# A change to a kernel

A Trainium2 kernel in raw Bass. Each change is traced through the code before it is run; then its result is given, and at the end why.

## The inputs

From the reference program:

~~~python
D_MODEL = 1024
BATCH = 1
SEQ = 128
DEPTH = 2
DEC_BATCH = 1
DEC_SEQ = 1024
PAST_LEN = 128
GRID_W = 64
HEAD_DIM = 64
ROPE_PAIRS = HEAD_DIM // 4
ROPE_THETA = 10000.0
Q_BLOCK = 128
EPS = 1e-6
DA_HEADS = 4
DA_VDIM = 2 * HEAD_DIM
DA_QK_W = DA_HEADS * 2 * HEAD_DIM
DA_W = DA_HEADS * DA_VDIM
ML_HEADS = 4
ML_DIM = 128
ML_W = ML_HEADS * ML_DIM
ML_CHUNK = 128
N_GATES = 2 * 2 * ML_HEADS
EVEN_WIDTHS = (DA_QK_W, DA_QK_W, DA_W, ML_W, ML_W, ML_W, ML_W, N_GATES)
EVEN_IN = 2 * DA_QK_W + DA_W + 4 * ML_W + N_GATES
MIX_W = DA_W + ML_W
GQA_Q_HEADS = 16
GQA_KV_HEADS = 4
GQA_GROUP = GQA_Q_HEADS // GQA_KV_HEADS
ODD_WIDTHS = (GQA_Q_HEADS * HEAD_DIM, GQA_KV_HEADS * HEAD_DIM, GQA_KV_HEADS * HEAD_DIM)
ODD_IN = (GQA_Q_HEADS + 2 * GQA_KV_HEADS) * HEAD_DIM
D_FF = -(-8 * D_MODEL // (3 * 256)) * 256
N_EVEN = (DEPTH + 1) // 2
N_ODD = DEPTH // 2
F32 = jnp.float32
kernel_name = 'hybrid_flow_diffattn_mlstm_gqa_step'
~~~

The reference program's inputs, by name, type and shape:

~~~text
x_prompt: float32 [1, 128, 1024]
x_sample: float32 [1, 1024, 1024]
c: float32 [1, 1024]
cache_da_k: float32 [1, 1, 128, 4, 2, 64]
cache_da_v: float32 [1, 1, 128, 4, 128]
state_mlstm_C: float32 [1, 1, 2, 4, 128, 128]
state_mlstm_n: float32 [1, 1, 2, 4, 128]
state_mlstm_m: float32 [1, 1, 2, 4]
cache_gqa_k: float32 [1, 1, 128, 4, 64]
cache_gqa_v: float32 [1, 1, 128, 4, 64]
c_ctx: float32 [1024]
norm1: float32 [2, 1024]
norm2: float32 [2, 1024]
w_mod: float32 [2, 1024, 6144]
b_mod: float32 [2, 6144]
w_in_even: float32 [1, 1024, 3600]
b_gate_even: float32 [1, 2, 2, 4]
qk_gain_even: float32 [1, 2, 2, 64]
lam_even: float32 [1, 4, 64]
da_norm_even: float32 [1, 128]
ml_norm_even: float32 [1, 128]
w_out_even: float32 [1, 1024, 1024]
w_in_odd: float32 [1, 1024, 1536]
qk_gain_odd: float32 [1, 2, 64]
w_out_odd: float32 [1, 1024, 1024]
w_ffn_in: float32 [2, 1024, 5632]
w_ffn_out: float32 [2, 2816, 1024]
~~~

## The kernel

This version passes the check below. Parts that the changes do not touch are left out, as marked.

~~~python
from contextlib import ExitStack
import numpy as np
import concourse.bass as bass
from concourse import mybir
F32 = mybir.dt.float32
F32R = mybir.dt.float32r
ACT = mybir.ActivationFunctionType
ALU = mybir.AluOpType
AX = mybir.AxisListType
P = 128
D = 1024
KB = D // P
NT = 9
# ... lines 14 to 25 left out
ML_D = 128
AUG = ML_D + 1
# ... lines 28 to 39 left out
class Link:
    def __init__(self, eng, sem, base=0):
        self.eng, self.sem, self.base, self.n = eng, sem, base, 0
    def __call__(self, ins):
        ins.then_inc(self.sem, 1)
        self.n += 1
        self.eng.wait_ge(self.sem, self.base + self.n)
class Program:
# ... lines 48 to 90 left out
    def load_parameters(self):
# ... lines 92 to 94 left out
        with ExitStack() as s:
# ... lines 96 to 98 left out
            with nc.Block() as block:
# ... lines 100 to 109 left out
                def _(dve):
# ... lines 111 to 113 left out
                    link(nc.vector.tensor_reduce(dots[:], prod[:], AX.X, ALU.add))
# ... lines 115 to 117 left out
                    link(nc.vector.tensor_scalar(self.map_weight[:, 1:2], self.map_weight[:, 1:2], -LAM_INIT, None, ALU.add))
# ... lines 119 to 123 left out
    def modulation(self):
# ... lines 125 to 130 left out
        with ExitStack() as s:
# ... lines 132 to 139 left out
            def over_chunks(eng, body):
                for layer in range(2):
                    for c in range(2):
                        body(layer, c, c, layer > 0)
                    with eng.Fori(1, MOD_CHUNKS // 2) as r:
                        for c in range(2):
                            body(layer, r * 2 + c, c, True)
            with nc.Block() as block:
                @block.sync
                def _(sync):
                    def body(layer, c, parity, again):
                        for h in range(2):
                            n = (layer * MOD_CHUNKS + c) * 2 + h
                            slot = 2 * parity + h
                            if again:
                                sync.wait_ge(w_lo_done, n - 3)
                            sync.dma_start(raw[:, slot], w_mod[layer, c, h]).then_inc(loaded[slot], 16)
# ... lines 157 to 159 left out
                    def body(layer, c, parity, again):
                        chunk = layer * MOD_CHUNKS + c
                        for h in range(2):
                            slot = 2 * parity + h
                            act.wait_ge(loaded[slot], (c - parity) * 8 + (layer * (MOD_CHUNKS // 2) + 1) * 16)
                            if again:
                                act.wait_ge(product, chunk - 1)
                            nc.scalar.activation(hi[:, slot], raw[:, slot], ACT.Copy).then_inc(w_hi_done, 1)
                    over_chunks(act, body)
                @block.vector
                def _(dve):
# ... lines 171 to 174 left out
                    def body(layer, c, parity, again):
                        chunk = layer * MOD_CHUNKS + c
                        for h in range(2):
                            slot = 2 * parity + h
                            dve.wait_ge(w_hi_done, chunk * 2 + h + 1)
                            nc.vector.tensor_tensor(lo[:, slot], raw[:, slot], hi[:, slot].bitcast(F32), ALU.subtract).then_inc(w_lo_done, 1)
                        if not (isinstance(c, int) and c == 0):
                            read_row(chunk - 1, 1 - parity, again)
# ... lines 183 to 187 left out
                    for layer in range(2):
                        for c in range(2):
                            body(layer, c, c, layer > 0)
                        with dve.Fori(1, MOD_CHUNKS // 2) as r:
# ... lines 192 to 197 left out
                        link(nc.vector.tensor_tensor(mod[:], acc[:, :, 0:2], bias[:, :, None].broadcast_to([P, 48, 2]), ALU.add))
                        nc.vector.tensor_tensor(mod[:], acc[:, :, 2:4], mod[:], ALU.add).then_inc(acc_read, 1)
                        dve.wait_ge(acc_read, layer + 1)
                        for which, name in ((0, "norm1"), (1, "norm2")):
                            gain = self.par(name)[:, layer * KB:(layer + 1) * KB]
                            scale = mod[:, 24 * which + 8:24 * which + 16, :]
                            link(nc.vector.scalar_tensor_tensor(out=self.norm_scale[layer][which][:], in0=scale, scalar=1.0,
                                                                in1=gain[:, :, None].broadcast_to([P, KB, 2]),
                                                                op0=ALU.add, op1=ALU.mult))
                @block.tensor
                def _(pe):
                    pe.wait_ge(split, 2)
                    def turn(chunk, c, parity):
# ... lines 211 to 215 left out
                    def body(layer, c, parity, again):
                        chunk = layer * MOD_CHUNKS + c
                        if again:
                            pe.wait_ge(row_read, chunk - 1)
                        for k in range(KB):
                            if k % 4 == 0:
                                pe.wait_ge(w_lo_done, chunk * 2 + k // 4 + 1)
                            slot, cols = 2 * parity + k // 4, slice((k % 4) * 512, (k % 4 + 1) * 512)
                            for part in ((hi, lo) if k == 0 else (lo, hi)):
                                if part is hi:
                                    mm = nc.tensor.matmul(rbank[:, parity], cond[:, k], hi[:, slot, cols], start=(k == 0), stop=(k == KB - 1))
                                else:
                                    nc.tensor.matmul(rbank[0:2, parity], cond[:, k, 0:2], lo[:, slot, cols], start=False, stop=False,
                                                     skip_group_check=True)
                        mm.then_inc(product, 1)
                        if not (isinstance(c, int) and c == 0):
                            turn(chunk - 1, c - 1, 1 - parity)
                    for layer in range(2):
# ... lines 234 to 237 left out
                        with pe.Fori(1, MOD_CHUNKS // 2) as r:
                            for c in range(2):
                                body(layer, r * 2 + c, c, True)
                        turn((layer + 1) * MOD_CHUNKS - 1, MOD_CHUNKS - 1, 1)
    def norm(self, layer, which):
# ... lines 243 to 245 left out
        first = layer == 0 and which == 0
# ... lines 247 to 249 left out
        loaded = [self.sem(f"x_loaded{t}") for t in range(NT)] if first else []
# ... lines 251 to 255 left out
        with ExitStack() as s:
# ... lines 257 to 261 left out
            with nc.Block() as block:
                @block.sync
                def _(sync):
                    if first:
# ... lines 266 to 271 left out
                def _(act):
                    for t in range(NT):
                        if first:
# ... lines 275 to 288 left out
                def _(dve):
                    dve.wait_ge(squared, NT)
                    nc.vector.tensor_scalar(ss[:], ss[:], 1.0 / D, EPS, ALU.mult, ALU.add).then_inc(rms, 1)
# ... lines 292 to 332 left out
    def project(self, weights, chunks, out=None, residual=None, normed=()):
# ... lines 334 to 344 left out
        def over_chunks(eng, body):
# ... lines 346 to 348 left out
            if chunks // 2 > 1:
                with eng.Fori(1, chunks // 2) as i:
# ... lines 351 to 354 left out
        with ExitStack() as s:
# ... lines 356 to 367 left out
            with nc.Block() as block:
                @block.sync
                def _(sync):
# ... lines 371 to 374 left out
                    if residual is not None:
                        src = self.t["x"] if residual["first"] else self.t["x_kept"]
                        sync.dma_start(self.x[:], src).then_inc(x_back, 16)
                    def body(c, parity, again):
                        last = isinstance(c, int) and c == chunks - 1
                        if not last:
                            for h in range(2):
                                unit = h + 3 - RAW
                                if isinstance(c, int) and c * 2 + unit <= 2:
                                    sync.wait_ge(first_lo, unit)
                                else:
                                    sync.wait_ge(lo_done, (c - 1) * 2 + unit)
                                sync.dma_start(raw[:, h % RAW], weights[c + 1, h]).then_inc(raw_loaded[h % RAW], 16)
                        if out is not None:
                            for t in range(NT):
                                if not (isinstance(c, int) and c < len(normed)):
                                    sync.wait_ge(tile_read, c * NT + t + 1)
                                elif t == 0:
                                    sync.wait_ge(gained, c * NT + 1)
                                else:
                                    sync.wait_ge(roped, c * NL + t)
                                sync.dma_start(out[c, t], ob[:, t]).then_inc(stored[t], 16)
# ... lines 397 to 401 left out
                def _(act):
# ... lines 403 to 408 left out
                    def body(c, parity, again):
                        fixed = isinstance(c, int)
                        if not (fixed and c == chunks - 1):
                            high(c + 1, 1 - parity, not (fixed and c == 0))
                        if fixed and c < len(normed):
                            w = normed[c][0] * HD
                            for t in range(NT):
                                n = c * NT + t
                                act.wait_ge(tile_read, n + 1)
                                if n >= 2:
                                    act.wait_ge(summed, n - 1)
                                nc.scalar.activation(sq[:, n % 2, 0:w], ob[:, t, 0:w], ACT.Square).then_inc(squared, 1)
# ... lines 421 to 423 left out
                def _(pool):
# ... lines 425 to 435 left out
                    def body(c, parity, again):
                        fixed = isinstance(c, int)
                        if not (fixed and c == chunks - 1):
                            low(c + 1, 1 - parity)
                        if fixed and c < len(normed):
                            for t in range(NT):
                                n, heads = c * NT + t, normed[c][0]
                                pool.wait_ge(summed, n + 1)
                                pool.tensor_tensor(rstd[:, n % 2, 0:heads], ss[:, n % 2, 0:heads], self.minus_half[:, 0:heads],
                                                   ALU.pow).then_inc(powed, 1)
                                if t > 0:
                                    gain(c, t - 1)
                            gain(c, NT - 1)
                    over_chunks(pool, body)
                @block.tensor
                def _(pe):
# ... lines 452 to 461 left out
                    def weights_made(c, h):
                        if isinstance(c, int) and c == 0:
# ... lines 464 to 466 left out
                    def body(c, parity, again):
                        def rhs(k):
                            cols = slice((k % 4) * 512, (k % 4 + 1) * 512)
                            return hi[:, parity, k // 4, cols], lo[:, parity, k // 4, cols]
                        for t in range(NT):
                            if t >= 3:
                                pe.wait_ge(tile_read, c * NT + t - 2)
                            elif not (isinstance(c, int) and c == 0):
                                pe.wait_ge(tile_read, c * NT + (t - 2))
                            mm = tile(bank[:, t % 3], t, rhs,
                                      (lambda h: weights_made(c, h)) if t == 0 else None)
                            mm.then_inc(tile_done, 1)
                    over_chunks(pe, body)
                @block.vector
                def _(dve):
# ... lines 482 to 491 left out
                    def sum_squares(c, t):
                        n, heads = c * NT + t, normed[c][0]
                        dve.wait_ge(squared, n + 1)
                        link(nc.vector.tensor_reduce(total[:, 0:heads], sq[:, n % 2, 0:heads * HD].rearrange("p (h d) -> p h d", d=HD),
                                                     AX.X, ALU.add))
                        nc.vector.tensor_scalar(ss[:, n % 2, 0:heads], total[:, 0:heads], 1.0 / HD, EPS, ALU.mult, ALU.add).then_inc(summed, 1)
# ... lines 498 to 503 left out
                    def rotary(c, t):
# ... lines 505 to 519 left out
                        nc.vector.tensor_tensor(x[:, 1], d, e, ALU.add).then_inc(roped, 1)
                    def body(c, parity, again):
                        fresh = isinstance(c, int) and c == 0
                        if isinstance(c, int) and c < len(normed):
# ... lines 524 to 533 left out
                        for t in range(NT):
# ... lines 535 to 537 left out
                            else:
# ... lines 539 to 545 left out
                                nc.vector.tensor_tensor(self.x[:, t, cols], self.x[:, t, cols], ob[:, slot],
                                                        ALU.add).then_inc(gated, 1)
                    over_chunks(dve, body)
    def feed_forward(self, layer, gate_rows):
# ... lines 550 to 559 left out
        def over_groups(eng, body):
            body(0, True, False)
            with eng.Fori(1, GROUPS - 1) as g:
                body(g, False, False)
            body(GROUPS - 1, False, True)
        with ExitStack() as s:
# ... lines 566 to 576 left out
            with nc.Block() as block:
                @block.sync
                def _(sync):
# ... lines 580 to 583 left out
                    def body(g, first, last):
                        for j, (u, nxt) in enumerate(TURN[:2] if last else TURN):
                            sync.wait_ge(lo_done, g * UNITS + (4 + j - RAW + 1))
                            sync.dma_start(raw[:, (4 + j) % RAW], w[layer, g + nxt, u]).then_inc(loaded[(4 + j) % RAW], 16)
# ... lines 588 to 594 left out
                def _(act):
# ... lines 596 to 600 left out
                    def body(g, first, last):
                        def turn(j):
                            u, nxt = TURN[j]
                            if nxt:
                                act.wait_ge(up_sum if u % 2 else gate_sum, g * 2 + u // 2 + 1)
                            elif not first:
                                act.wait_ge(y_sum, g * 18)
                            make(g * (UNITS // RAW) + (4 + j) // RAW + 1, (4 + j) % RAW, u)
                        turn(0)
                        turn(1)
                        for b in range(2):
                            act.wait_ge(gate_sum, g * 2 + b + 1)
                            for n in range(NC3):
                                m = 3 * b + n
                                if m >= NC3 or not first:
                                    act.wait_ge(vec, g * 18 + 3 * (m - NC3) + 3)
                                nc.scalar.activation(sg[:, n], gbank[:, n, 0:TC], ACT.Silu).then_inc(silu_done, 1)
                            if not last:
                                turn(2 + 2 * b)
                                turn(3 + 2 * b)
                    over_groups(act, body)
                @block.gpsimd
                def _(pool):
# ... lines 624 to 626 left out
                    def add(g, m):
                        t, half = m // 2, m % 2
                        pool.wait_ge(y_read, g * 18 + m + 1)
                        cols = slice(half * 512, (half + 1) * 512)
                        pool.tensor_tensor(self.x[:, t, cols], self.x[:, t, cols], y[:, m % YB], ALU.add).then_inc(added, 1)
                    for u in range(4):
                        make(u + 1, u % RAW, u)
                    def body(g, first, last):
                        for j, (u, nxt) in enumerate(TURN[:2] if last else TURN):
                            make(g * UNITS + 4 + j + 1, (4 + j) % RAW, u)
                        for m in range(18):
                            if not first:
                                pool.wait_ge(added, g * 18 + m - 17)
                            add(g, m)
                    over_groups(pool, body)
                @block.tensor
                def _(pe):
# ... lines 644 to 660 left out
                    def body(g, first, last):
                        for b in range(2):
                            if b == 1:
                                gate(g, 1, False)
                            fresh = first and b == 0
                            mm = hidden(ubank, 2 * b + 1, g * UNITS + 2 * b + 2, None if fresh else (vec, g * 18 + 9 * b - 2))
                            mm.then_inc(up_sum, 1)
                        if not last:
                            gate(g + 1, 0, False)
                        pe.wait_ge(vec, g * 18 + 18)
                        pe.wait_ge(lo_done, g * UNITS + 6)
                        for m in range(18):
                            t, half = m // 2, m % 2
                            cols = slice(half * 512, (half + 1) * 512)
                            mine = slice(t * P, (t + 1) * P)
                            if m >= 2 or not first:
                                pe.wait_ge(y_read, g * 18 + m - 1)
                            for b in range(2):
                                nc.tensor.matmul(ybank[:, half], hid_hi[:, b, mine], hi[:, 4 + b, cols], start=(b == 0), stop=False)
                                nc.tensor.matmul(ybank[:, half], hid_hi[:, b, mine], lo[:, 4 + b, cols], start=False, stop=False)
                                mm = nc.tensor.matmul(ybank[:, half], hid_lo[:, b, mine], hi[:, 4 + b, cols], start=False, stop=(b == 1))
                            mm.then_inc(y_sum, 1)
# ... lines 683 to 685 left out
                def _(dve):
                    def body(g, first, last):
                        for b in range(2):
                            for n in range(NC3):
                                m = 3 * b + n
                                cols = slice(n * TC, (n + 1) * TC)
                                dve.wait_ge(up_sum, g * 2 + b + 1)
                                dve.wait_ge(silu_done, g * 6 + m + 1)
                                nc.vector.tensor_tensor(sg[:, n], sg[:, n], ubank[:, n, 0:TC], ALU.mult).then_inc(vec, 1)
                                dve.wait_ge(vec, g * 18 + 3 * m + 1)
                                nc.vector.tensor_copy(hid_hi[:, b, cols], sg[:, n]).then_inc(vec, 1)
                                dve.wait_ge(vec, g * 18 + 3 * m + 2)
                                nc.vector.tensor_tensor(hid_lo[:, b, cols], sg[:, n], hid_hi[:, b, cols].bitcast(F32),
                                                        ALU.subtract).then_inc(vec, 1)
                        for m in range(18):
                            t, half = m // 2, m % 2
                            dve.wait_ge(y_sum, g * 18 + m + 1)
                            if m >= YB or not first:
                                dve.wait_ge(added, g * 18 + m - YB + 1)
                            nc.vector.tensor_tensor(y[:, m % YB], ybank[:, half], gate_rows[:, 0 if t == 0 else 1, half * 512:half * 512 + 512],
                                                    ALU.mult).then_inc(y_read, 1)
# ... lines 707 to 795 left out
    def differential_queries(self, src, keys, values):
# ... lines 797 to 817 left out
        def step_units(t, h, kind):
# ... lines 819 to 827 left out
            else:
                nxt = None if kind == "last" else Unit(t + 1, 0, False)
            return x, back(x), back(back(x)), nxt
        def over_steps(eng, step):
# ... lines 832 to 835 left out
            with eng.Fori(2, NL) as t:
                for h in range(M):
                    step(*step_units(t, h, "latent"))
            for h in range(M):
                step(*step_units(NL, h, "last"))
            step(None, Unit(NL, M - 1, False), Unit(NL, M - 2, False), None)
            step(None, None, Unit(NL, M - 1, False), None)
        with ExitStack() as s2:
# ... lines 844 to 868 left out
            with nc.Block() as block:
                @block.sync
                def _(sync):
                    def load(t, h):
                        heads = src[0, t] if isinstance(t, int) else src[0, bass.ds(t, 1)].rearrange("a p x -> p (a x)")
# ... lines 874 to 878 left out
                    with sync.Fori(1, NT) as t:
# ... lines 880 to 883 left out
                def _(pool):
                    def row_sum(x, m):
# ... lines 886 to 891 left out
                        else:
                            base = x.s + 3 * m
                            pool.tensor_tensor(sum_, parts[:, 0:1], parts[:, 1:2], ALU.add).then_inc(summed, 1)
                            pool.wait_ge(summed, base + 1)
                            pool.tensor_tensor(sum_, sum_, parts[:, 2:3], ALU.add).then_inc(summed, 1)
# ... lines 897 to 921 left out
                def _(pe):
# ... lines 923 to 942 left out
                    def turn(v, i):
# ... lines 944 to 972 left out
                    def score_chunks(x, first, end, nxt):
                        if x is None:
                            return
                        for n in range(first, end):
# ... lines 977 to 980 left out
                    def step(x, v, w, nxt):
                        half = x.chunks if x is not None else 0
                        score_chunks(x, 1, half + 1, nxt)
                        turn(w, 2)
# ... lines 985 to 992 left out
                        turn(v, 0)
                        turn(v, 1)
# ... lines 995 to 1003 left out
                def _(act):
# ... lines 1005 to 1031 left out
                    def tile_hi(t):
                        act.wait_ge(on_turned, t + 1)
                        cols = slice(t * P, (t + 1) * P) if isinstance(t, int) else bass.ds(t * P, P)
# ... lines 1035 to 1053 left out
                def _(dve):
# ... lines 1055 to 1073 left out
                    def mix(v):
# ... lines 1075 to 1077 left out
                        nc.vector.scalar_tensor_tensor(out=first_map[:, v.slot, cols], in0=second_map[:, cols], scalar=total[:, v.slot, 1:2],
                                                       in1=first_map[:, v.slot, cols], op0=ALU.mult, op1=ALU.add).then_inc(mixed, 1)
# ... lines 1080 to 1086 left out
                    def take_output(w):
# ... lines 1088 to 1090 left out
                        nc.vector.tensor_tensor(on[:, w.h], obank[:, 0:P], low_part[:], ALU.add).then_inc(o_read, 1)
                    def mean_squares(t):
                        dve.wait_ge(squared, t + 1)
                        nc.vector.tensor_reduce(st[:, 0], on2[:], AX.X, ALU.add).then_inc(o_reduced, 1)
                        dve.wait_ge(o_reduced, t + 1)
                        nc.vector.tensor_scalar(st[:, 1], st[:, 0], 1.0 / P, EPS, ALU.mult, ALU.add).then_inc(averaged, 1)
                    def tile_lo(t):
                        dve.wait_ge(on_hi, t + 1)
                        cols = slice(t * P, (t + 1) * P) if isinstance(t, int) else bass.ds(t * P, P)
# ... lines 1100 to 1122 left out
    def grouped_queries(self, src, keys, values):
# ... lines 1124 to 1145 left out
        def step_units(t, g, kind):
# ... lines 1147 to 1155 left out
            else:
                nxt = None if kind == "last" else Unit(t + 1, 0, False)
            return x, back(x), back(back(x)), nxt
        def over_steps(eng, step):
# ... lines 1160 to 1163 left out
            with eng.Fori(2, NL) as t:
                for g in range(M):
                    step(*step_units(t, g, "latent"))
            for g in range(M):
                step(*step_units(NL, g, "last"))
            step(None, Unit(NL, M - 1, False), Unit(NL, M - 2, False), None)
            step(None, None, Unit(NL, M - 1, False), None)
        with ExitStack() as s2:
# ... lines 1172 to 1188 left out
            with nc.Block() as block:
                @block.sync
                def _(sync):
                    def load(t, g):
                        heads = src[g // 2, t] if isinstance(t, int) else src[g // 2, bass.ds(t, 1)].rearrange("a p x -> p (a x)")
# ... lines 1194 to 1198 left out
                    with sync.Fori(1, NT) as t:
# ... lines 1200 to 1203 left out
                def _(pool):
                    def scale(x, m):
# ... lines 1206 to 1211 left out
                        else:
                            pool.tensor_tensor(sum_, parts[:, 0:1], parts[:, 1:2], ALU.add).then_inc(summed, 1)
                            pool.wait_ge(summed, x.sums + (3 * m + 1))
                            pool.tensor_tensor(sum_, sum_, parts[:, 2:3], ALU.add).then_inc(summed, 1)
# ... lines 1216 to 1219 left out
                    def split_output(w):
                        pool.wait_ge(o_read, w.n + 1)
                        cols = slice(w.t * P, (w.t + 1) * P) if isinstance(w.t, int) else bass.ds(w.t * P, P)
# ... lines 1223 to 1234 left out
                def _(pe):
# ... lines 1236 to 1258 left out
                    def turn(v, i, nxt):
# ... lines 1260 to 1288 left out
                    def step(x, v, w, nxt):
                        turn(w, 4, None)
                        next_scores(x, 0, 0, nxt)
                        turn(w, 5, None)
# ... lines 1293 to 1295 left out
                        turn(w, 6, None)
                        product(w, 2)
                        next_scores(x, 0, 2, nxt)
                        turn(w, 7, None)
                        next_scores(x, 1, 0, nxt)
                        product(w, 3)
                        turn(w, 8, None)
# ... lines 1303 to 1308 left out
                        turn(v, 0, nxt)
                        next_scores(x, 2, 0, nxt)
                        turn(v, 1, None)
# ... lines 1312 to 1315 left out
                        turn(v, 2, None)
                        next_scores(x, 3, 0, nxt)
                        product(w, 8)
                        turn(v, 3, None)
# ... lines 1320 to 1375 left out
                def _(dve):
# ... lines 1377 to 1404 left out
                    def take_output(w):
# ... lines 1406 to 1408 left out
                        nc.vector.tensor_tensor(oT[0:HD], obank[0:HD, 0:M:2], low_part[:, 0:M:2], ALU.add)
                        nc.vector.tensor_tensor(oT[HD:P], obank[0:HD, 1:M:2], low_part[:, 1:M:2], ALU.add).then_inc(o_read, 1)
# ... lines 1411 to 1427 left out
    def mlstm_gates(self):
# ... lines 1429 to 1434 left out
        with ExitStack() as s:
# ... lines 1436 to 1448 left out
            with nc.Block() as block:
                @block.vector
                def _(dve):
# ... lines 1452 to 1461 left out
                    link(nc.vector.tensor_scalar(chunks(gi[:]), gb[0:R, :, 0:TC], bias[0:R, 0:1], None, ALU.add))
                    link(nc.vector.tensor_copy(chunks(gf[:]), gb[64:64 + R, :, 0:TC]))
                    link(nc.vector.tensor_scalar(gf[:], gf[:], bias[0:R, 1:2], None, ALU.add))
# ... lines 1465 to 1470 left out
                    for p, step in sets:
                        link(nc.vector.tensor_tensor_scan(bsum[p, ::step], carry[p, ::step], gf[p, ::step], 0.0, ALU.mult, ALU.add))
                        for a, b, init in ((0, P, 0.0), (P, TOK, m0[p])):
                            view = lambda x: x[p, a:b][:, ::step]
                            link(nc.vector.tensor_tensor_scan(view(m), view(gf), view(gi), init, ALU.add, ALU.max))
# ... lines 1476 to 1482 left out
                    for p, step in sets:
                        last = P - 1 if step > 0 else 0
# ... lines 1485 to 1491 left out
                        link(nc.vector.tensor_tensor(tiles(ws), tiles(a), over(tiles(r)[:, :, last:last + 1]), ALU.subtract))
                        link(nc.vector.tensor_tensor(tiles(dec), over(mp[p, :, None]), over(tiles(r)[:, :, last:last + 1]), ALU.subtract))
# ... lines 1494 to 1537 left out
    def mlstm(self, src):
        nc = self.nc
        H, W = ML_H, ML_D
# ... lines 1541 to 1543 left out
        vv = self.sb(s, "ml_v", [P, NT, H, AUG])
# ... lines 1545 to 1547 left out
        CT = self.sb(s, "ml_state", [P, 2, H, AUG])
# ... lines 1549 to 1551 left out
        with ExitStack() as s2:
# ... lines 1553 to 1557 left out
            with nc.Block() as block:
# ... lines 1559 to 1568 left out
                def _(pool):
                    pool.memset(vv[:, :, :, W:AUG], 1.0)
# ... lines 1571 to 1583 left out
                            mm = nc.tensor.matmul(sb_[:, t % 2, cols], kT[:, t % 2, cols], qT[:, t, cols], start=True, stop=True)
                        mm.then_inc(scored, 1)
                    for t in range(NT):
                        pe.wait_ge(k_scaled, t + 1)
                        if t >= 2:
                            pe.wait_ge(q_read, t - 1)
                            pe.wait_ge(k_read, t - 1)
                        for h in range(H):
                            cols = slice(h * P, (h + 1) * P)
                            nc.tensor.transpose(qb[:, t % 2, cols], q[:, t % 2, cols], self.ident)
                            mm = nc.tensor.transpose(kb[:, t % 2, cols], kk[:, t, cols], self.ident)
                        mm.then_inc(turned, 1)
                        if t > 0:
                            scores(t - 1)
                    scores(NT - 1)
                @block.scalar
                def _(act):
                    for t in range(NT):
                        act.wait_ge(turned, t + 1)
                        nc.scalar.activation(qT[:, t], qb[:, t % 2], ACT.Copy).then_inc(q_read, 1)
                @block.vector
                def _(dve):
                    for t in range(NT):
                        dve.wait_ge(turned, t + 1)
                        if t >= 2:
                            dve.wait_ge(scored, t - 1)
                        nc.vector.tensor_copy(kT[:, t % 2], kb[:, t % 2]).then_inc(k_read, 1)
                        if t > 0:
                            dve.wait_ge(scored, t)
                            nc.vector.tensor_copy(ST[:, t - 1], sb_[:, (t - 1) % 2]).then_inc(s_read, 1)
                    dve.wait_ge(scored, NT)
                    nc.vector.tensor_copy(ST[:, NT - 1], sb_[:, (NT - 1) % 2]).then_inc(s_read, 1)
        state_out, state_in = self.sem("ml_state_out"), self.sem("ml_state_in")
        staged_c, staged_q, staged_k, pool_state, pool_h = (self.sem("ml_" + x) for x in ("cols", "q_copy", "k_weighted", "decayed", "h_added"))
        r_turned, w_done, pt_done, num_done, inter_done, upd_done = (self.sem("ml_" + x) for x in ("r_turned", "w_done", "pt_done", "num_done", "inter_done", "upd_done"))
        own, state_done, h_turn, h_done, arg_done, sums_read = (self.sem("ml_" + x) for x in
            ("vector", "state_done", "h_turn", "h_done", "arg_done", "sums_read"))
        with ExitStack() as s2:
            col = self.sb(s2, "ml_cols", [P, 2, 6, H])
            qs = self.sb(s2, "ml_q_stage", [P, 2, H * P])
            kw = self.sb(s2, "ml_k_weighted", [P, 2, H * W])
            arg = self.sb(s2, "ml_arg", [P, 2, H * P])
            wt = self.sb(s2, "ml_weights", [P, 2, H * P])
            pt = self.sb(s2, "ml_weighted", [P, 2, H * P])
            inter = self.sb(s2, "ml_inter", [P, H, AUG])
            num = self.sb(s2, "ml_num", [P, H, AUG])
            hn = self.sb(s2, "ml_h_turn", [P, 2, H, W])
            den = self.sb(s2, "ml_den", [P, 3, H])
            rb = self.ps(s2, "ml_r_bank", [P, 512])
            ab = self.ps(s2, "ml_num_banks", [P, 2, 2, 256])
            bb = self.ps(s2, "ml_inter_banks", [P, 2, 2, 256])
            ub = self.ps(s2, "ml_update_banks", [P, 2, 2, 256])
            halves = lambda x: x.rearrange("p (a b) e -> p a b e", a=2)
            def turn_of(step, d):
                context = isinstance(step, int) and step == 0
# ... lines 1639 to 1651 stand in the diff
                    sync.wait_ge(state_done, 2)
                    sync.dma_start(self.t["new_state"], CT[:]).then_inc(state_out, 16)
                    sync.wait_ge(state_out, 16)
                    sync.dma_start(CT[:], self.t["state"]).then_inc(state_in, 16)
                @block.gpsimd
                def _(pool):
                    def stage(n, d, tile, first):
                        if not first:
                            pool.wait_ge(h_turn, n - 1)
# ... lines 1661 to 1666 stand in the diff
                    def decay(n, d):
                        pool.wait_ge(state_in, 16)
# ... lines 1669 to 1689 stand in the diff
                        pe.wait_ge(staged_c, n + 1)
                        if not (isinstance(n, int) and n == 0):
                            pe.wait_ge(arg_done, n)
# ... lines 1693 to 1699 stand in the diff
                        if not first:
                            pe.wait_ge(staged_q, n + 1)
                            pe.wait_ge(state_in, 16)
                            pe.wait_ge(state_done, n - 1)
                            for h in range(H):
                                mm = nc.tensor.matmul(bb[:, h // 2, h % 2, 0:AUG], qs[:, d, h * P:(h + 1) * P], CT[:, d, h],
                                                      start=True, stop=True)
                            mm.then_inc(inter_done, 1)
# ... lines 1708 to 1723 stand in the diff
                def _(act):
                    def weights(n, d, tile, first):
                        act.wait_ge(arg_done, n + 1)
# ... lines 1727 to 1733 stand in the diff
                    over_turns(act, body)
                @block.vector
                def _(dve):
                    def weight_arg(n, d, tile, first):
                        mask = self.par("mask_fwd" if d == 0 else "mask_bwd")
                        dve.wait_ge(r_turned, n + 1)
                        nc.vector.scalar_tensor_tensor(out=arg[:, d].rearrange("p (h t) -> p h t", h=H), in0=rb[:].rearrange("p (h t) -> p h t", h=H),
                                                       scalar=-1.0, in1=mask[:, None, :].broadcast_to([P, H, P]),
                                                       op0=ALU.mult, op1=ALU.add).then_inc(arg_done, 1)
# ... lines 1743 to 1760 stand in the diff
                        if first:
                            nc.vector.tensor_copy(halves(num[:]), ab[:, :, :, 0:AUG]).then_inc(sums_read, 1)
                        else:
                            link(nc.vector.tensor_tensor(halves(inter[:]), bb[:, :, :, 0:AUG],
                                                         halves(col[:, d, WI, :, None].broadcast_to([P, H, AUG])), ALU.mult))
                            nc.vector.tensor_tensor(halves(num[:]), ab[:, :, :, 0:AUG], halves(inter[:]), ALU.add).then_inc(sums_read, 1)
                        dve.wait_ge(sums_read, n + 1)
                        dn = num[:, :, W]
                        link(nc.vector.scalar_tensor_tensor(out=den[:, 0], in0=dn, scalar=-1.0, in1=dn, op0=ALU.mult, op1=ALU.max))
                        link(nc.vector.tensor_tensor(den[:, 1], den[:, 0], col[:, d, EM], ALU.max))
                        link(nc.vector.reciprocal(den[:, 2], den[:, 1]))
# ... lines 1772 to 1777 stand in the diff
        o_loaded = [self.sem(f"mo_loaded{i}") for i in range(2)]
        own, squares, powed, sig, ready, turned, hi_done, lo_done = (self.sem("mo_" + x) for x in
            ("vector", "squares", "pow", "sigmoid", "ready", "turned", "hi", "lo"))
        with ExitStack() as s2:
            og = self.sb(s2, "ml_gate", [P, 2, H * W])
            st = self.sb(s2, "ml_stats", [P, 3, NT * H])
            bank = self.ps(s2, "ml_turned", [P, 2, 512])
            with nc.Block() as block:
                @block.sync
                def _(sync):
                    for t in range(NT):
                        if t >= 2:
                            sync.wait_ge(ready, t - 1)
                        sync.dma_start(og[:, t % 2], src[6, t]).then_inc(o_loaded[t % 2], 16)
                @block.gpsimd
                def _(pool):
                    pool.wait_ge(squares, 1)
                    pool.tensor_tensor(st[:, 2], st[:, 1], self.minus_half[:, 0:NT * H], ALU.pow).then_inc(powed, 1)
                @block.scalar
                def _(act):
                    for t in range(NT):
                        act.wait_ge(o_loaded[t % 2], 16 * (t // 2 + 1))
                        nc.scalar.activation(og[:, t % 2], og[:, t % 2], ACT.Sigmoid).then_inc(sig, 1)
                        if t > 0:
                            act.wait_ge(turned, t)
                            nc.scalar.activation(self.hi[:, 4:8, (t - 1) * P:t * P], bank[:, (t - 1) % 2].rearrange("p (a b) -> p a b", a=4),
                                                 ACT.Copy).then_inc(hi_done, 1)
                    act.wait_ge(turned, NT)
                    nc.scalar.activation(self.hi[:, 4:8, (NT - 1) * P:NT * P], bank[:, (NT - 1) % 2].rearrange("p (a b) -> p a b", a=4),
                                         ACT.Copy).then_inc(hi_done, 1)
                @block.vector
                def _(dve):
                    link = Link(dve, own)
                    flat = hs[:].rearrange("p t h w -> p (t h w)")
                    sq = ST[:].rearrange("p t x -> p (t x)")
                    link(nc.vector.tensor_tensor(sq, flat, flat, ALU.mult))
                    link(nc.vector.tensor_reduce(st[:, 0], sq.rearrange("p (x w) -> p x w", w=W), AX.X, ALU.add))
                    nc.vector.tensor_scalar(st[:, 1], st[:, 0], 1.0 / W, EPS, ALU.mult, ALU.add).then_inc(squares, 1)
                    dve.wait_ge(powed, 1)
                    def low(t):
                        dve.wait_ge(hi_done, t + 1)
                        cols = slice(t * P, (t + 1) * P)
                        nc.vector.tensor_tensor(self.lo[:, 4:8, cols], bank[:, t % 2].rearrange("p (a b) -> p a b", a=4),
                                                self.hi[:, 4:8, cols].bitcast(F32), ALU.subtract).then_inc(lo_done, 1)
                    for t in range(NT):
                        r = st[:, 2, t * H:(t + 1) * H]
                        link(nc.vector.tensor_tensor(hs[:, t], hs[:, t], r[:, :, None].broadcast_to([P, H, W]), ALU.mult))
                        link(nc.vector.tensor_tensor(hs[:, t], hs[:, t], self.par("ml_norm")[:, None, :].broadcast_to([P, H, W]), ALU.mult))
                        dve.wait_ge(sig, t + 1)
                        nc.vector.tensor_tensor(hs[:, t].rearrange("p h w -> p (h w)"), hs[:, t].rearrange("p h w -> p (h w)"), og[:, t % 2],
                                                ALU.mult).then_inc(ready, 1)
                        if t > 0:
                            low(t - 1)
                    low(NT - 1)
# ... lines 1832 to 1880 left out
    def half_layer(self, layer, w_out, first):
        with ExitStack() as s:
            gate = self.sb(s, "gate_tokens", [P, 2, D])
            self.gate_rows(layer, 0, gate)
            self.project(w_out, 2, residual=dict(gate=gate, first=first))
# ... lines 1886 to 1892 left out
_OUT = [("y", (P, NT, D)), ("new_k_even", (P, 512)), ("new_v_even", (P, 512)), ("new_k_odd", (P, 256)),
        ("new_v_odd", (P, 256)), ("new_state", (P, 2, ML_H, AUG)), ("new_m", (8, 1))]
# ... lines 1895 to 1897 left out
def layout(i):
# ... lines 1899 to 1927 left out
    def halves(w):
        return f(w.reshape(2, 4, P, w.shape[1] // 512, 512).transpose(3, 0, 2, 1, 4).reshape(-1, 2, P, 2048))
    w = np.asarray(i["w_in_even"])[0]
    out["w_in_even"] = halves(w[:, :3584])
# ... lines 1932 to 1934 left out
    out["w_out_even"] = halves(np.asarray(i["w_out_even"])[0])
    out["w_in_odd"] = halves(np.asarray(i["w_in_odd"])[0])
    out["w_out_odd"] = halves(np.asarray(i["w_out_odd"])[0])
# ... lines 1938 to 1968 left out
~~~

## The check

Each version is built for the chip and then run in the instruction-level simulator with its race detector on. The run must end, and the outputs must be finite and agree with the reference within bounds. A version can fail by a data race, a semaphore race, a deadlock, NaN or inf, wrong values, a read of memory that it has not written, or a refusal by the build. The simulator fills memory that was never written with NaN and refuses most reads of bytes that still belong to an earlier tile.

## Change 1, to the kernel above

~~~diff
--- before.py
+++ after.py
@@ -1639,13 +1639,15 @@
                 tile = 0 if context else (step if d == 0 else step * (-1) + NT)
                 return step * 2 + d, d, tile, context
             def over_turns(eng, body):
-                body(turn_of(0, 0), turn_of(0, 1))
-                body(turn_of(0, 1), turn_of(1, 0))
-                with eng.Fori(1, NT - 1) as i:
-                    body(turn_of(i, 0), turn_of(i, 1))
-                    body(turn_of(i, 1), turn_of(i + 1, 0))
-                body(turn_of(NT - 1, 0), turn_of(NT - 1, 1))
-                body(turn_of(NT - 1, 1), None)
+                body(turn_of(0, 0), turn_of(0, 1), None)
+                body(turn_of(0, 1), turn_of(1, 0), turn_of(0, 0))
+                body(turn_of(1, 0), turn_of(1, 1), turn_of(0, 1))
+                body(turn_of(1, 1), turn_of(2, 0), turn_of(1, 0))
+                with eng.Fori(2, NT - 1) as i:
+                    body(turn_of(i, 0), turn_of(i, 1), turn_of(i - 1, 1))
+                    body(turn_of(i, 1), turn_of(i + 1, 0), turn_of(i, 0))
+                body(turn_of(NT - 1, 0), turn_of(NT - 1, 1), turn_of(NT - 2, 1))
+                body(turn_of(NT - 1, 1), None, turn_of(NT - 1, 0))
             with nc.Block() as block:
                 @block.sync
                 def _(sync):
@@ -1661,6 +1663,8 @@
                         pool.tensor_copy(col[:, d], self.gate_cols[:, bass.ds(tile, 1), :, d, :].rearrange("p a q h -> p (a q) h")).then_inc(staged_c, 1)
                         pool.tensor_copy(qs[:, d], qT[:, bass.ds(tile, 1), :].rearrange("p a x -> p (a x)")).then_inc(staged_q, 1)
                         pool.wait_ge(staged_c, n + 1)
+                        if not first:
+                            pool.wait_ge(upd_done, n - 1)
                         k = kk[:, bass.ds(tile, 1), :].rearrange("p a (h w) -> p (a h) w", h=H)
                         pool.tensor_tensor(kw[:, d].rearrange("p (h w) -> p h w", h=H), k, col[:, d, WS, :, None].broadcast_to([P, H, W]),
                                            ALU.mult).then_inc(staged_k, 1)
@@ -1669,21 +1673,23 @@
                         pool.wait_ge(inter_done, n - 1)
                         pool.tensor_tensor(CT[:, d], CT[:, d], col[:, d, DEC, :, None].broadcast_to([P, H, AUG]),
                                            ALU.mult).then_inc(pool_state, 1)
-                    def add(n, d, tile):
+                    def add(n, d, tile, first):
                         pool.wait_ge(h_turn, n + 1)
+                        if not (isinstance(n, int) and n == 0):
+                            pool.wait_ge(h_done, n)
                         out = hs[:, bass.ds(tile, 1)].rearrange("p a h w -> p (a h) w")
                         pool.tensor_tensor(out, out, hn[:, d], ALU.add).then_inc(h_done, 1)
-                    def body(turn, nxt):
+                    def body(turn, nxt, last):
                         n, d, tile, first = turn
+                        if nxt is not None:
+                            stage(*nxt)
                         if not first:
                             decay(n, d)
-                        if nxt is not None:
-                            stage(*nxt)
-                        if not (isinstance(n, int) and n == 0):
-                            pool.wait_ge(h_done, n)
-                        add(n, d, tile)
+                        if last is not None:
+                            add(*last)
                     stage(*turn_of(0, 0))
                     over_turns(pool, body)
+                    add(*turn_of(NT - 1, 1))
                 @block.tensor
                 def _(pe):
                     def turn_r(n, d, tile, first):
@@ -1693,7 +1699,7 @@
                         for h in range(H):
                             mm = nc.tensor.transpose(rb[:, h * P:(h + 1) * P], col[:, d, RR, h:h + 1].to_broadcast([P, P]), self.ident)
                         mm.then_inc(r_turned, 1)
-                    def body(turn, nxt):
+                    def body(turn, nxt, last):
                         n, d, tile, first = turn
                         if not (isinstance(n, int) and n == 0):
                             pe.wait_ge(sums_read, n)
@@ -1708,16 +1714,16 @@
                         if nxt is not None:
                             turn_r(*nxt)
                         v = lambda h: vv[:, bass.ds(tile, 1), h, :].rearrange("p a e -> p (a e)")
+                        pe.wait_ge(pt_done, n + 1)
+                        for h in range(H):
+                            mm = nc.tensor.matmul(ab[:, h // 2, h % 2, 0:AUG], pt[:, d, h * P:(h + 1) * P], v(h), start=True, stop=True)
+                        mm.then_inc(num_done, 1)
                         pe.wait_ge(staged_k, n + 1)
                         if not (isinstance(n, int) and n == 0):
                             pe.wait_ge(state_done, n)
                         for h in range(H):
                             mm = nc.tensor.matmul(ub[:, h // 2, h % 2, 0:AUG], kw[:, d, h * P:(h + 1) * P], v(h), start=True, stop=True)
                         mm.then_inc(upd_done, 1)
-                        pe.wait_ge(pt_done, n + 1)
-                        for h in range(H):
-                            mm = nc.tensor.matmul(ab[:, h // 2, h % 2, 0:AUG], pt[:, d, h * P:(h + 1) * P], v(h), start=True, stop=True)
-                        mm.then_inc(num_done, 1)
                     turn_r(*turn_of(0, 0))
                     over_turns(pe, body)
                 @block.scalar
@@ -1727,7 +1733,7 @@
                         for h in range(H):
                             cols = slice(h * P, (h + 1) * P)
                             nc.scalar.activation(wt[:, d, cols], arg[:, d, cols], ACT.Exp, bias=col[:, d, A, h:h + 1]).then_inc(w_done, 1)
-                    def body(turn, nxt):
+                    def body(turn, nxt, last):
                         if nxt is not None:
                             weights(*nxt)
                     weights(*turn_of(0, 0))
@@ -1743,18 +1749,11 @@
                     def weighted_scores(n, d, tile, first):
                         dve.wait_ge(w_done, (n + 1) * H)
                         nc.vector.tensor_tensor(pt[:, d], wt[:, d], ST[:, bass.ds(tile, 1), :].rearrange("p a x -> p (a x)"), ALU.mult).then_inc(pt_done, 1)
-                    def body(turn, nxt):
+                    def body(turn, nxt, last):
                         n, d, tile, first = turn
                         link = Link(dve, own, n * 3 if first else (n - 2) * 4 + 6)
                         if nxt is not None:
                             weight_arg(*nxt)
-                        dve.wait_ge(upd_done, n + 1)
-                        upd = ub[:, :, :, 0:AUG]
-                        if first:
-                            nc.vector.tensor_copy(halves(CT[:, d]), upd).then_inc(state_done, 1)
-                        else:
-                            dve.wait_ge(pool_state, n - 1)
-                            nc.vector.tensor_tensor(halves(CT[:, d]), halves(CT[:, d]), upd, ALU.add).then_inc(state_done, 1)
                         if nxt is not None:
                             weighted_scores(*nxt)
                         dve.wait_ge(num_done, n + 1)
@@ -1772,6 +1771,13 @@
                         if not first:
                             dve.wait_ge(h_done, n - 1)
                         nc.vector.tensor_tensor(hn[:, d], num[:, :, 0:W], den[:, 2, :, None].broadcast_to([P, H, W]), ALU.mult).then_inc(h_turn, 1)
+                        dve.wait_ge(upd_done, n + 1)
+                        upd = ub[:, :, :, 0:AUG]
+                        if first:
+                            nc.vector.tensor_copy(halves(CT[:, d]), upd).then_inc(state_done, 1)
+                        else:
+                            dve.wait_ge(pool_state, n - 1)
+                            nc.vector.tensor_tensor(halves(CT[:, d]), halves(CT[:, d]), upd, ALU.add).then_inc(state_done, 1)
                     weight_arg(*turn_of(0, 0))
                     weighted_scores(*turn_of(0, 0))
                     over_turns(dve, body)
~~~

### Trace

1. The diff, hunk by hunk:
   - `over_turns`: bodies take a third turn (the previous one), step 1 is peeled, and the loop is `Fori(2, NT - 1)`.
   - `stage`: gains `pool.wait_ge(upd_done, n - 1)` before writing `kw[:, d]`.
   - Pool `add`/`body`: `stage(*nxt)` goes before `decay`; `add` runs one turn late; the `h_done` wait moves into `add`; a last `add(*turn_of(NT - 1, 1))` follows the loop.
   - PE `body`: signature; the `ab` matmuls (`num_done`) go before the `ub` matmuls (`upd_done`).
   - ACT `body`: signature only.
   - DVE `body`: the state update (`ub` to `CT`, `state_done`) moves from before `weighted_scores` to after `h_turn`.

2. Turn coverage. With `NT` = 9, n = 2*step + d runs 0..17. The peeled calls give n = 0,1,2,3; i = 2..7 gives 4..15; the tail gives 16 and 17. `last` is n - 1 everywhere: None, T0, T1, T2, then `turn_of(i - 1, 1)` = 2i - 1 and `turn_of(i, 0)`, then T15 and T16. Pool adds T0..T16 in the loop and T17 afterwards, so 18 adds, each once. For `turn_of(i - 1, 1)` the tile is 9 - (i - 1) = 8..3, inside `NT`. `turn_of` returns four values, and `add(n, d, tile, first)` takes four. All four users of `over_turns` (pool, pe, act, dve) have the three-argument body.

3. Can the new Pool order deadlock?
   - Pool: `stage(0)`, `stage(1)`; body(1): `stage(2)` needs `h_turn` 1 and `upd_done` 1, then `add(0)`.
   - DVE turn 0: `weight_arg(1)` needs `r_turned` 2, which PE gives from `staged_c` 2 and `arg_done` 1. Then pt(1), `num_done` 1 and `h_turn` 1, with `upd_done` 1 needed only afterwards.
   - PE turn 0: r(1), ab(0) on `pt_done` 1, ub(0) on `staged_k` 1. Both are available.
   - PE turn 1: `sums_read` 1; r(2) on `staged_c` 3, released by `h_turn` 1; ab(1) on `pt_done` 2; ub(1) on `state_done` 1. DVE turn 1 needs no `h_done` (`first`), and reaches `h_turn` 2 and `state_done` 2. Sync then moves the state out and in.
   - Turn 2: bb(2) on `state_in`, `staged_q` 3 and `state_done` 1 gives `inter_done` 1. Pool body(2): `stage(3)` on `h_turn` 2 and `upd_done` 2, then `decay(2)` on `inter_done` 1, then `add(1)`. DVE(2) needs `h_done` 1 from `add(0)` in body(1), and `pool_state` 1 from `decay(2)`. All have a producer that precedes.

4. Middle, n = 10. Pool body(10): `stage(11)` needs `h_turn` 10 and `upd_done` 10, both from turn 9; `decay(10)` needs `inter_done` 9, from bb(10), which does not wait on turn 10's DVE work; `add(9)` needs `h_turn` 10. DVE(10) needs `h_done` 9, the adds 0..8, and `add(8)` is in Pool body(9). PE ub(10) needs `state_done` 10, from DVE turn 9. Every wait points backwards. Last: DVE(17) needs `h_done` 16 (`add(15)`, body(16)) and `pool_state` 16 (`decay(17)`, body(17)). The final `add(17)` needs `h_turn` 18 and `h_done` 17. No cycle remains.

5. `kw[:, d]`: previously `h_turn` came after the wait on `upd_done`, so stage's `h_turn` wait protected `kw`. That implication is lost now. Can `stage(n)` overwrite it while ub(n - 2) reads? `pool.wait_ge(upd_done, n - 1)` means ub(0..n-2) completed, and stands before the write. For n = 2 it needs count 1, the slot-0 reader.

6. `qs[:, d]` and `col[:, d]` are still written after only `h_turn` n - 1. The reader of `qs` is bb(n - 2). Before `h_turn`, DVE waited on `num_done` n - 1, whose matmul follows bb on PE; the Trainium skill's TensorE page states that matmuls complete in program order. `col` readers: PE's RR and ACT's A are finished through `r_turned` and `w_done`; DVE's WI and EM reads precede `h_turn` on DVE, with the den links waited.

7. Two `col` readers are on Pool itself: WS by kw(n - 2) and DEC by `decay(n - 2)`. Formerly `h_turn` implied `pool_state`, and it no longer does. Is the write in `stage(n)` free to pass the DEC read? Both are Pool instructions over the same 128 partitions, `decay(n - 2)` issued first, with `add(n - 3)` between. The Trainium skill's GPSIMD page says core k serves its own 16 partitions of every instruction and starts N+1 only after finishing its share of N; its warning concerns partitions another core wrote. Here each core overwrites only what it has itself finished reading. This is a write after a read, the weakest point of the change, yet ordered by the core.

8. `CT`: `decay(n)` waits on `inter_done` n - 1, so bb(n) has read; bb(n) waited on `state_done` n - 1, so update(n - 2) has landed. Update(n) waits on `pool_state` n - 1, exactly decays 2..n. The DMA out needs `state_done` 2, and `decay(2)` and bb(2) need `state_in` 16. Moving the update later shifts nothing here.

9. PSUM. `ub`: ub(n) waits on `state_done` n, so update(n - 1) has read it. `ab` and `bb`: PE body n waits on `sums_read` n first. `rb`: r(n + 1) waits on `arg_done` n + 1. The three pairs are each 4096 bytes per partition, two banks, so DVE reading `ab` while PE writes `ub` uses different banks. DVE reads `bb` without its own `inter_done` wait; `num_done` still follows bb on PE after the swap.

10. `hn[:, d]`: written after `h_done` n - 1, which includes `add(n - 2)`, the slot's reader. `hs`: turns 9 and 10 both hit tile 5, and turns 0 and 1 both hit tile 0; the wait in `add` on `h_done` n orders the read after the previous write. `h_done` is still incremented only by Pool, in sequence, so its meaning stays unique.

11. DVE scratch. `pt[:, d]` for n + 1 was last read by ab(n - 1), and DVE passed `num_done` n one turn earlier. `num` in turn n + 1 after hn(n): in middle turns `weight_arg` waits on `r_turned`, through the stage that waited on `h_turn`. Turn 17 lacks that wait and now reaches num(17) before `pool_state` 16. What remains is hn(16) reading `num` before update(16), inter(17) and num(17) on the same strict-FIFO DVE queue, with inter(17) waited by its link. The reader has streamed its input before those. Link bases are unchanged: three links in a first turn, four in others, and the update has none.

12. Weighing: no wait lacks a producer, and each moved cross-engine access has a count that covers it. Values and the order of the `hs` sums are unchanged. The riskiest new access is Pool's overwrite of `col[:, d]` after `decay(n - 2)`, closed by in-order execution per core. If the detector wants a semaphore there or at num(17), a data race would be reported; that is the lesser possibility. Forecast: it passes.

Verdict before the run: it passes the check (chance of passing: 82 in 100).

### Result

The version failed with a data race.

~~~text
RaceCondition: Single-core race (core 0)
WRITE(ml_cols_66) without proper synchronization with prior op READ(ml_cols_66) which is Pool instruction #83, but this WRITE is only synchronized with Pool instructions through #80.
Prior Instruction I-3905 :  PL TensorTensor wait:S[ml_inter_done_90]>=1 out=[dt.float32@ml_state_60_set:[[1032, 128], [1, 516]]] in=[dt.float32@ml_state_60_set:[[1032, 128], [1, 516]], dt.float32@ml_cols_66_set+20:[[48, 128], [1, 4], [0, 129]]] op=AluOpType.mult  update:S[ml_decayed_84]++1
Current Instruction I-3910 :  PL TensorCopy wait:S[ml_h_turn_94]>=3 out=[dt.float32@ml_cols_66_set:[[48, 128], [1, 24]]] in=[dt.float32@gate_cols_30_set+96:[[432, 128], [8, 6], [1, 4]]]  update:S[ml_cols_81]++1
~~~

## Trying a fix

The prior line waits `ml_inter_done` >= 1, so it is `decay(2)` reading DEC in `col[:, 0]`; the current line waits `ml_h_turn` >= 3, so it is the `col` copy of `stage(4)`. Counting back from #83 gives `kw`, `qs` and `col` of `stage(3)`; #80 is that `col` copy, covered by the wait on `staged_c` 4. Formerly `h_turn` followed `pool_state`; moving the state update behind `h_turn` removed that cover. Step 7 saw the pair but trusted queue order, which the check does not accept. `stage(n)` must wait for `decay(n - 2)`, the increment `pool_state` n - 3, from n = 4 on. Waiting before the `col` write keeps the new order. `kw(n - 2)`, the WS reader, already lies before `staged_c` n.

~~~diff
--- before.py
+++ after.py
@@ -1661,4 +1661,6 @@
                         if not first:
                             pool.wait_ge(h_turn, n - 1)
+                        if not (isinstance(n, int) and n < 4):
+                            pool.wait_ge(pool_state, n - 3)
                         pool.tensor_copy(col[:, d], self.gate_cols[:, bass.ds(tile, 1), :, d, :].rearrange("p a q h -> p (a q) h")).then_inc(staged_c, 1)
                         pool.tensor_copy(qs[:, d], qT[:, bass.ds(tile, 1), :].rearrange("p a x -> p (a x)")).then_inc(staged_q, 1)
~~~

The wait covers `decay(n - 2)`, issued one body earlier on Pool and dependent only on `inter_done` n - 3, so no cycle arises. Later `pool_state` increments follow the wait in Pool order. Turns 2 and 3 have no earlier decay and skip it. A hidden fault could remain where `num` is rewritten in turn 17, but the link on `inter` covers `hn(16)` by DVE order. A pass is likely. Chance of passing: 87 in 100.

The patched version passed the check.

The run confirms the missing `pool_state` count; the patched version was not run on a chip. The patch cures the reported race and keeps the change's new order. It gives up only the freedom of `stage(n)` to write `col` and `qs` before `decay(n - 2)` completes. The forecast's "dependent only on `inter_done` n - 3" is false: `decay` also has `pool.wait_ge(state_in, 16)`.

## Why change 1 failed

The rule comes from the message: Pool issue order does not order a write behind an earlier Pool read; a wait or an explicit drain must.

On a chip (not run), both operands cover 128 partitions from the same start, so the same core handles the same bytes, and finishes its share first by the Trainium skill's GPSIMD page. Only the checker objects.

The trace in hindsight. Step 7 found the pair and the lost implication, "Formerly `h_turn` implied `pool_state`, and it no longer does", then closed it with "yet ordered by the core". That answers for the chip; the forecast was about the race detector, and no wait was produced for it. Step 12 repeated the closure and left the detector as the lesser possibility.

The printed kernel already has Pool wait on its own semaphores before it reads what it wrote: `pool.wait_ge(staged_c, n + 1)`, `pool.wait_ge(added, g * 18 + m - 17)`, and the `h_done` wait, all over the same partitions. Tracing which Pool count `h_turn` 3 carries would have stopped at `staged_c` 4, before `decay(2)`.

The second doubt, num(17) in step 11, is not a fault: `inter`'s `link` wait in turn 17 completes after hn(16) on the same queue. The patched version has the same lines there and passed the check. Steps 5, 8 and 10 hold.

To carry over. When a wait moves behind an increment that other engines wait on, list what that increment used to prove, same-engine Pool read-then-overwrite pairs included. For this checker, close each pair with a wait on a semaphore count that reaches the read or a later Pool compute instruction, not with Pool's issue order.
